# A change to a kernel

A Trainium2 kernel in Tile. Each change is traced through the code before it is run; then its result is given, and at the end why.

## The inputs

From the reference program:

~~~python
D_MODEL = 1024
BATCH = 1
SEQ = 512
DEPTH = 2
GRID_W = 64
CTX_LEN = 256
NORM_EPS = 1e-6
ATT_HEADS = 8
ATT_KV_HEADS = 2
HEAD_DIM = 64
ATT_WIDTH = ATT_HEADS * HEAD_DIM
KV_WIDTH = ATT_KV_HEADS * HEAD_DIM
ROPE_THETA = 10000.0
ROPE_FREQS = HEAD_DIM // 4
Q_BLOCK = 128
CONV_WIDTH = 512
POOL_WIDTH = 512
POOL_WINDOWS = (2, 4, 8, 16)
POOL_GROUP = POOL_WIDTH // 4
SSD_HEADS = 8
SSD_HEAD_DIM = 64
SSD_WIDTH = SSD_HEADS * SSD_HEAD_DIM
SSD_GROUPS = 2
SSD_STATE = 64
SSD_CHUNK = 128
SSD_CONV_CH = SSD_WIDTH + 2 * SSD_GROUPS * SSD_STATE
DT_MIN = 1e-3
DT_MAX = 1e-1
N_BRANCH = 4
BRANCH_WIDTH = 512
D_FF = 2816
IN_SPLITS = (ATT_WIDTH, KV_WIDTH, KV_WIDTH,
             CONV_WIDTH, CONV_WIDTH, CONV_WIDTH,
             POOL_WIDTH,
             SSD_WIDTH, SSD_CONV_CH, 2 * SSD_HEADS,
             N_BRANCH * D_MODEL)
IN_DIM = 768 + 1536 + 512 + 512 + 768 + 16 + 4096
kernel_name = "hybrid_parallel_gqa_conv_pool_ssd_adaln"
F32 = jnp.float32
~~~

The reference program's inputs, by name, type and shape:

~~~text
x: float32 [1, 512, 1024]
c: float32 [1, 1024]
ctx: float32 [1, 256, 1024]
c_ctx: float32 [1024]
w_mod: float32 [2, 1024, 6144]
b_mod: float32 [2, 6144]
norm_mix: float32 [2, 1024]
w_in: float32 [2, 1024, 8208]
q_norm: float32 [2, 64]
k_norm: float32 [2, 64]
conv_short: float32 [2, 3, 512]
pool_w: float32 [2, 4, 128, 128]
pool_scale: float32 [2, 512]
ssd_conv_w: float32 [2, 3, 768]
ssd_conv_b: float32 [2, 768]
ssd_dt_bias: float32 [2, 2, 8]
ssd_a_log: float32 [2, 2, 8]
ssd_d: float32 [2, 8]
ssd_norm: float32 [2, 512]
w_branch: float32 [2, 4, 512, 1024]
w_out: float32 [2, 1024, 1024]
norm_ffn: float32 [2, 1024]
w_up: float32 [2, 1024, 5632]
ffn_conv: float32 [2, 3, 5632]
w_down: float32 [2, 2816, 1024]
final_norm: float32 [1024]
~~~

## The kernel

This version passes the check below. Parts that the changes do not touch are left out, as marked.

~~~python
from itertools import chain
import numpy as np
import concourse.bass as bass
import concourse.tile as tile
from concourse import mybir
F32 = mybir.dt.float32
F32R = mybir.dt.float32r
I32 = mybir.dt.int32
AF = mybir.ActivationFunctionType
ALU = mybir.AluOpType
AX = mybir.AxisListType
P = 128
D = 1024
KD = 8
NL = 512
NX = 256
T = NL + NX
LAT = (0, NL)
CTX = (NL, NX)
EPS = 1e-6
WINDOWS = (2, 4, 8, 16)
NPAIR = 22
GROUPS = ((5, 5, 5, 7), (5, 5, 6, 6))
MT = {"q": 0, "k": 4, "v": 5, "bg": 6, "cg": 10, "u": 14, "pu": 18, "z": 22, "xbc": 26}
C_ID, C_ONE, C_LE, C_GE, C_GT, C_LT, C_EDGE = 0, 128, 256, 384, 512, 640, 768
C_N = 768 + 4 * 2 * 8
Q_NM, Q_NF, Q_CS, Q_FC, Q_XW, Q_XB, Q_PS, Q_SN, Q_BM = 0, 8, 16, 28, 160, 178, 184, 188, 192
Q_N = 192 + 48
R_QN, R_KN, R_DB, R_AL, R_SD = 0, 64, 128, 144, 160
R_N = 168
def drain(gen):
    for _ in gen:
        pass
def interleave(main, side):
    owed = 0.0
    for want in main:
        owed += want
        while owed > 0:
            got = next(side, None)
            if got is None:
                break
            owed -= got
def mixed(main, side, start, every):
    for i, cost in enumerate(main):
        yield cost
        if i >= start and (i - start) % every == 0:
            yield next(side, 0.0)
    yield from side
class Kernel:
    def __init__(self, tc, a, o):
        self.tc, self.nc, self.a, self.o = tc, tc.nc, a, o
    def tt(self, out, in0, in1, op, eng=None):
        return (eng or self.nc.vector).tensor_tensor(out=out, in0=in0, in1=in1, op=op)
    def stt(self, out, in0, scalar, in1, op0, op1):
        return self.nc.vector.scalar_tensor_tensor(out=out, in0=in0, scalar=scalar, in1=in1, op0=op0, op1=op1)
    def ts(self, out, in0, s1, op0, s2=None, op1=None, eng=None):
        kw = {} if op1 is None else {"op1": op1}
        (eng or self.nc.vector).tensor_scalar(out=out, in0=in0, scalar1=s1, scalar2=s2, op0=op0, **kw)
    def pool(self, name, side="left", space=None):
        kw = {} if space is None else {"space": space}
        cm = self.tc.tile_pool(name=name, bufs=1, side=side, reuse_waits="tile", **kw)
        p = cm.__enter__()
        self.cms[id(p)] = (cm, p)
        return p
    def close(self, *pools):
        for p in pools:
            self.cms.pop(id(p))[0].__exit__(None, None, None)
    def split(self, hi, lo, src):
        self.nc.scalar.copy(hi, src)
        return self.tt(lo, src, hi.bitcast(F32), ALU.subtract)
    def weights(self, src, n):
        self.turn += 1
        pool = self.wp if self.w2 is None or self.turn % 2 else self.w2
        wh = pool.tile([P, 1024], F32R, name="wh", tag="wh", bufs=2)
        wl = pool.tile([P, 1024], F32R, name="wl", tag="wl", bufs=2)
        return self.split_weights(src, n, wh, wl)
    def split_weights(self, src, n, wh, wl):
        raw = self.wp.tile([P, 1024], F32, name="wraw", tag="wraw", bufs=2)
        self.nc.sync.dma_start(out=raw[:, :n], in_=src)
        self.split(wh[:, :n], wl[:, :n], raw[:, :n])
        return wh, wl
    def banks(self, **bufs):
        if getattr(self, "psum", None) is not None:
            self.close(self.psum)
        self.bufs = bufs
        self.psum = self.pool("psum", space=bass.MemoryType.PSUM)
    def acc(self, n):
        return self.aux("mm", n, "mm")
    def aux(self, tag, n=512, name="aux", dt=F32):
        return self.psum.tile([P, 512], dt, name=name, tag=tag, bufs=self.bufs[tag])[:, :n]
    def mm(self, w, mov, segs):
        res = []
        for t0, n in segs:
            out = self.acc(n)
            for k in range(len(mov)):
                self.passes(out, w, mov, k, (t0, n))
            res.append((t0, n, out))
        return res
    def passes(self, out, w, mov, k, seg):
        t0, n = seg
        (wh, wl), (xh, xl) = w, mov[k]
        a, b = wh[:, k * P : (k + 1) * P], wl[:, k * P : (k + 1) * P]
        x0, x1 = xh[:, t0 : t0 + n], xl[:, t0 : t0 + n]
        self.nc.tensor.matmul(out, lhsT=a, rhs=x0, start=(k == 0), stop=False)
        self.nc.tensor.matmul(out, lhsT=a, rhs=x1, start=False, stop=False)
        self.nc.tensor.matmul(out, lhsT=b, rhs=x0, start=False, stop=(k == len(mov) - 1))
    def proj(self, l, mt, segs):
        if (l, mt) in self.early:
            return self.early.pop((l, mt))
        return self.mm(self.weights(self.a["w_in"][l, mt], 1024), self.h, segs)
    def transposes(self, src, tiles, exact=False, tag="b"):
        res = []
        for lo in range(0, tiles, 4):
            n = min(4, tiles - lo)
            tp = self.aux(tag, n * P, "tp", F32R if exact else F32)
            for j in range(n):
                self.nc.tensor.transpose(tp[:, j * P : (j + 1) * P], src(lo + j), self.identr if exact else self.ident)
            res.append((lo, n, tp.bitcast(F32)))
        return res
    def rsqrt(self, pool, src, shape, inv, tag):
        v = pool.tile(shape, F32, name="rs_v", tag=tag + "v", bufs=1)
        y = pool.tile(shape, F32, name="rs_y", tag=tag + "y", bufs=2)
        t = pool.tile(shape, F32, name="rs_t", tag=tag + "t", bufs=1)
        self.ts(v, src, inv, ALU.mult, EPS, ALU.add)
        yi = y.bitcast(I32)
        self.ts(yi, v.bitcast(I32), 1, ALU.logical_shift_right)
        self.ts(yi, yi, -1.0, ALU.mult, float(0x5F3759DF), ALU.add)
        for _ in range(3):
            self.tt(t, y, y, ALU.mult)
            self.stt(t, t, -0.5, v, ALU.mult, ALU.mult)
            self.stt(y, t, 1.5, y, ALU.add, ALU.mult)
        return y
    def rows_rstd(self, pool, chunks, n, inv, eng=None, rb=None, ss=None):
        nc = self.nc
        acc = pool.tile([P, NL], F32, name="nacc", tag="nacc", bufs=1)
        for k, src in enumerate(chunks):
            if k == 0:
                nc.scalar.activation(acc[:, :n], src, AF.Square)
            else:
                sq = pool.tile([P, NL], F32, name="nsq", tag="nsq", bufs=2)
                nc.scalar.activation(sq[:, :n], src, AF.Square)
                self.tt(acc[:, :n], acc[:, :n], sq[:, :n], ALU.add, eng)
        return self.row_scale(pool, acc, n, inv, rb, ss)
    def row_scale(self, pool, acc, n, inv, rb=None, ss=None):
        nc = self.nc
        nt = n // P
        if ss is None:
            ss = self.aux("c", nt, "nss")
        for i in range(nt):
            nc.tensor.matmul(ss[:, i : i + 1], lhsT=acc[:, i * P : (i + 1) * P], rhs=self.ones[:, 0:1], start=True, stop=True)
        y = self.rsqrt(pool, ss, [P, nt], inv, f"n{nt}")
        if rb is None:
            rb = self.aux("a", n, "rb")
        for i in range(nt):
            nc.tensor.transpose(rb[:, i * P : (i + 1) * P], y[:, i : i + 1].to_broadcast([P, P]), self.ident)
        return rb
    def x_rstd(self, pool, seg, eng=None, rb=None, ss=None):
        t0, n = seg
        return self.rows_rstd(pool, [self.x[:, k, t0 : t0 + n] for k in range(KD)], n, 1.0 / D, eng, rb, ss)
    def norm_chunk(self, pool, l, which, cond, seg, k, rb, dst):
        t0, n = seg
        t = pool.tile([P, NL], F32, name="nt", tag="nt", bufs=4)
        gs = self.gains[l, which][:, cond, k : k + 1]
        sh = self.mod[:, l, 3 * which, k, cond : cond + 1]
        self.stt(t[:, :n], self.x[:, k, t0 : t0 + n], gs, rb, ALU.mult, ALU.mult)
        hi, lo = (h[:, t0 : t0 + n] for h in dst[k])
        self.nc.scalar.activation(hi, t[:, :n], AF.Identity, bias=sh)
        self.stt(lo, t[:, :n], sh, hi.bitcast(F32), ALU.add, ALU.subtract)
    def norm_h(self, pool, l, which, cond, seg, dst):
        rb = self.x_rstd(pool, seg)
        for k in range(KD):
            self.norm_chunk(pool, l, which, cond, seg, k, rb, dst)
    def new_h(self):
        return [
            (
                self.hp.tile([P, T], F32R, name=f"hh{k}", tag=f"hh{k}", bufs=1),
                self.hp.tile([P, T], F32R, name=f"hl{k}", tag=f"hl{k}", bufs=1),
            )
            for k in range(KD)
        ]
    def first_norm(self):
        nc, a = self.nc, self.a
        xp = self.pool("x0", "right")
        self.x = xp.tile([P, KD, T], F32, name="x")
        pool = self.pool("n0", "right")
        cond = pool.tile([P, KD, 32], F32, name="cond32")
        nc.gpsimd.memset(cond, 0.0)
        nc.vector.tensor_copy(cond[:, :, 0:2], self.cond)
        def block(b):
            raw = pool.tile([P, KD, 512], F32, name="mraw0", tag="mraw0", bufs=4)
            for q in range(2):
                nc.sync.dma_start(out=raw[:, 4 * q : 4 * q + 4], in_=a["w_modm"][b, :, 4 * q : 4 * q + 4])
            raws.append(raw)
        def tokens(c):
            t0, m = (LAT, CTX)[c]
            for q in range(2):
                nc.sync.dma_start(out=self.x[:, 4 * q : 4 * q + 4, t0 : t0 + m], in_=a["x" if c == 0 else "ctx"][:, 4 * q : 4 * q + 4])
        raws = []
        order = "x0kc1v23"
# ... lines 200 to 207 left out
        rb = self.psum.tile([P, 2 * NL], F32, name="rb", tag="s", bufs=1)
        rbs = pool.tile([P, T], F32, name="rbs")
        def rstd(c):
            t0, m = (LAT, CTX)[c]
            acc = pool.tile([P, 2, NL], F32, name="nacc", tag="nacc", bufs=2)
            for q in range(2):
                sq = pool.tile([P, 4, NL], F32, name="nsq4", tag="nsq4", bufs=2)
                nc.scalar.activation(sq[:, :, :m], self.x[:, 4 * q : 4 * q + 4, t0 : t0 + m], AF.Square)
                if q == 0:
                    self.tt(acc[:, :, :m], sq[:, 0:2, :m], sq[:, 2:4, :m], ALU.add)
                else:
                    self.tt(sq[:, 0:2, :m], sq[:, 0:2, :m], sq[:, 2:4, :m], ALU.add)
                    self.tt(acc[:, :, :m], acc[:, :, :m], sq[:, 0:2, :m], ALU.add)
            self.tt(acc[:, 0, :m], acc[:, 0, :m], acc[:, 1, :m], ALU.add)
            self.row_scale(pool, acc[:, 0, :m], m, 1.0 / D, rb[:, t0 : t0 + m], self.aux("b", m // P, "nss"))
            nc.scalar.copy(rbs[:, t0 : t0 + m], rb[:, t0 : t0 + m])
        def chunks(c, js):
            seg = (LAT, CTX)[c]
            for j in js:
                self.norm_chunk(pool, 0, 0, c, seg, j, rbs[:, seg[0] : seg[0] + seg[1]], self.h)
            for (_, w), out in zip(early, outs):
                for k in js:
                    self.passes(out[c], w, self.h, k, seg)
        rstd(0)
        gains = self.gains[0, 0] = self.cp.tile([P, 2, KD], F32, name="gs", tag="gs00")
        outs = [[self.acc(m) for _, m in (LAT, CTX)] for _ in early]
        for b in range(4):
            rows = self.aux("b", P, "modrow")
            for k in range(KD):
                for i in range(4):
                    nc.tensor.matmul(rows[32 * i : 32 * i + 32, :], lhsT=cond[:, k], rhs=raws[b][:, k, i * P : (i + 1) * P], start=(k == 0), stop=(k == KD - 1))
            r = pool.tile([P, P], F32, name="mrow", tag="mrow", bufs=2)
            nc.vector.tensor_copy(r, rows)
            ps = self.aux("b", P, "modps")
            nc.tensor.transpose(ps, r, self.ident)
            j0 = 2 * b
            for p in range(2):
                q = Q_BM + p * KD + j0
                self.tt(self.mod[:, 0, p, j0 : j0 + 2], ps[:, 64 * p : 64 * p + 64].rearrange("p (j c) -> p j c", c=32)[:, :, 0:2], self.par[:, 0, q : q + 2][:, :, None].to_broadcast([P, 2, 2]), ALU.add)
            q = Q_NM + j0
            for c in range(2):
                self.stt(gains[:, c, j0 : j0 + 2], self.mod[:, 0, 1, j0 : j0 + 2, c], 1.0, self.par[:, 0, q : q + 2], ALU.add, ALU.mult)
            chunks(0, (j0, j0 + 1))
            if b == 0:
                rstd(1)
            else:
                chunks(1, (j0 - 2, j0 - 1))
        chunks(1, (6, 7))
        self.early = {(0, mt): [(t0, m, o) for o, (t0, m) in zip(out, (LAT, CTX))] for (mt, _), out in zip(early, outs)}
        self.close(pool, xp)
    def mod_steps(self, l, p, conds, pool, bufs=2):
        nc = self.nc
        acc = [pool.tile([P, D], F32, name=f"macc{c}", tag=f"macc{c}", bufs=1) for c in range(conds)]
        for k in range(KD):
            raw = pool.tile([P, 1024], F32, name="mraw", tag="mraw", bufs=bufs)
            nc.sync.dma_start(out=raw, in_=self.a["w_modk"][l, p, k])
            for c in range(conds):
                s = self.cond[:, k, c : c + 1]
                if k == 0:
                    self.ts(acc[c], raw, s, ALU.mult)
                else:
                    self.stt(acc[c], raw, s, acc[c], ALU.mult, ALU.add)
            yield 0.0
        for c in range(conds):
            for lo, n, tp in self.transposes(lambda j: acc[c][:, j * P : (j + 1) * P], KD):
                r = pool.tile([P, 4], F32, name="mred", tag="mred", bufs=2)
                nc.vector.tensor_reduce(out=r, in_=tp.rearrange("p (j q) -> p j q", q=P), axis=AX.X, op=ALU.add)
                q = Q_BM + p * KD + lo
                self.tt(self.mod[:, l, p, lo : lo + 4, c], r, self.par[:, l, q : q + 4], ALU.add)
            yield 0.0
    def mods(self, l, parts, conds, pool):
        for p in parts:
            yield from self.mod_steps(l, p, conds, pool)
    def mod_gains(self, l, which, conds):
        q = Q_NM if which == 0 else Q_NF
        self.gains[l, which] = self.cp.tile([P, 2, KD], F32, name="gs", tag=f"gs{l}{which}")
        for c in range(conds):
            self.stt(self.gains[l, which][:, c], self.mod[:, l, 3 * which + 1, :, c], 1.0, self.par[:, l, q : q + KD], ALU.add, ALU.mult)
    def rope_tables(self, l, off, pool):
        g = self.row[:, l, off : off + 64]
        ct = pool.tile([P, 8, 64], F32, name="ct", tag="ct", bufs=1)
        st = pool.tile([P, 8, 64], F32, name="st", tag="st", bufs=1)
        self.nc.sync.dma_start(out=ct, in_=self.a["rope"][0])
        self.nc.sync.dma_start(out=st, in_=self.a["rope"][1])
        self.tt(ct, ct, g[:, None, :].to_broadcast([P, 8, 64]), ALU.mult)
        for a in range(2):
            for b in range(2):
                d0, s0 = a * 32 + b * 16, a * 32 + (1 - b) * 16
                self.tt(st[:, :, d0 : d0 + 16], st[:, :, d0 : d0 + 16], g[:, None, s0 : s0 + 16].to_broadcast([P, 8, 16]), ALU.mult)
        return ct, st, g
    def token_major(self, l, mt, segs, ap_):
        raw = ap_.tile([P, T], F32, name="araw", tag="araw", bufs=1)
        n = 0
        for t0, m, ps in self.proj(l, mt, segs):
            self.nc.scalar.copy(raw[:, t0 : t0 + m], ps)
            n += m
        return self.transposes(lambda i: raw[:, i * P : (i + 1) * P], n // P)
    def heads_ready(self, l, mt, segs, tabs, ap_):
        nc = self.nc
        tok = ap_.tile([P, 12, 64], F32, name="atok", tag="atok", bufs=1)
        sq = ap_.tile([P, 12, 64], F32, name="asq", tag="atmp", bufs=2)
        h2 = 0
        for lo, m, tp in self.token_major(l, mt, segs, ap_):
            tpv = tp.rearrange("p (g d) -> p g d", d=64)
            h2 = 2 * (lo + m)
            nc.scalar.copy(tok[:, 2 * lo : h2], tpv)
            nc.scalar.activation(sq[:, 2 * lo : h2], tpv, AF.Square)
        ss = ap_.tile([P, 12], F32, name="ass", tag="ass", bufs=2)
        nc.vector.tensor_reduce(out=ss[:, :h2], in_=sq[:, :h2], axis=AX.X, op=ALU.add)
        r = self.rsqrt(ap_, ss[:, :h2], [P, h2], 1.0 / 64, f"a{h2}")
        self.tt(tok[:, :h2], tok[:, :h2], r[:, :, None].to_broadcast([P, h2, 64]), ALU.mult)
        ct, st, g = tabs
        b = ap_.tile([P, 12, 64], F32, name="ab", tag="atmp", bufs=2)
# ... lines 321 to 327 left out
        if h2 > 8:
            self.tt(tok[:, 8:h2], tok[:, 8:h2], g[:, None, :].to_broadcast([P, h2 - 8, 64]), ALU.mult)
        return tok, h2 // 2
    def attn_keys(self, l, ap_):
# ... lines 332 to 334 left out
        tok, _ = self.heads_ready(l, MT["k"], segs, tabs, ap_)
# ... lines 336 to 338 left out
        for g in range(2):
            kT = ap_.tile([P, 2, T], F32R, name=f"kT{g}", tag=f"kT{g}", bufs=1)
            stk = ap_.tile([P, 6, 2, 2, 64], F32R, name="stk", tag="stk", bufs=1)
# ... lines 342 to 346 left out
            for part in range(2):
                for i0, m, tp in self.transposes(lambda i: stk[:, i, part].rearrange("p a d -> p (a d)"), 6, exact=True):
                    nc.scalar.copy(kT[:, part, i0 * P : (i0 + m) * P], tp)
            self.kT.append(kT)
        self.v = ap_.tile([P, 6, 2, 2, 64], F32R, name="vst", tag="vst", bufs=1)
        for lo, m, tp in self.token_major(l, MT["v"], segs, ap_):
            tpv = tp.rearrange("p (t g d) -> p t g d", g=2, d=64)
            for g in range(2):
                self.split(self.v[:, lo : lo + m, g, 0], self.v[:, lo : lo + m, g, 1], tpv[:, :, g])
        yield 6.0
    def attn_query(self, l, pair, segs, tabs, ap_):
# ... lines 358 to 360 left out
        stk = ap_.tile([P, 6, 2, 2, 64], F32R, name="stk", tag="stk", bufs=1)
        for h in range(2):
            hi = stk[:, :nt, h, 0]
            nc.scalar.mul(hi, tk[:, :, h], -0.125)
            self.stt(stk[:, :nt, h, 1], tk[:, :, h], -0.125, hi.bitcast(F32), ALU.mult, ALU.subtract)
        yield None
        qT = ap_.tile([P, 2, T if nt > 4 else NL], F32R, name="qT", tag="qT", bufs=2)
        for h in range(2):
            for i0, m, tp in self.transposes(lambda i: stk[:, i, h].rearrange("p a d -> p (a d)"), nt, exact=True):
                nc.scalar.copy(qT[:, h, i0 * P : (i0 + m) * P], tp)
        yield qT, nt
    def attn_core(self, pair, qT, nt, ap_):
        nc = self.nc
        g = pair // 2
        aT = ap_.tile([P, T], F32, name="aT", tag="aT", bufs=1)
        for i in range(nt):
# ... lines 377 to 380 left out
            pt = [ap_.tile([P, 6, 2, P], F32R, name=f"pt{j}", tag=f"pt{j}", bufs=2) for j in range(2)]
            for h in range(2):
                sc = self.psum.tile([P, 2 * NL], F32, name="s", tag="s", bufs=self.bufs["s"])
# ... lines 384 to 387 left out
                mn = ap_.tile([P, 1], F32, name="mn", tag="mn", bufs=4)
                nc.vector.tensor_reduce(out=mn, in_=sv, axis=AX.X, op=ALU.min)
                pr = ap_.tile([P, T], F32, name="pr", tag="pr", bufs=2)
                rs = ap_.tile([P, 2], F32, name="rs", tag="rsum", bufs=4)
                nc.scalar.activation(pr[:, :keys], sv, AF.Exp, scale=-1.0, bias=mn, accum_out=rs[:, 0:1])
                nc.vector.reciprocal(rs[:, 1:2], rs[:, 0:1])
                nc.scalar.mul(pr[:, :keys], pr[:, :keys], rs[:, 1:2])
                for c0, m, tp in self.transposes(lambda c: pr[:, c * P : (c + 1) * P], nk):
                    self.split(pt[0][:, c0 : c0 + m, h], pt[1][:, c0 : c0 + m, h], tp.rearrange("p (c q) -> p c q", q=P))
            ov = self.aux("b", 256, "ov")
            for j in range(2):
# ... lines 399 to 407 left out
            lo = ap_.tile([P, P], F32, name="olo", tag="olo", bufs=1)
# ... lines 409 to 414 left out
        n = nt * P
        nc.sync.dma_start(out=self.bout[0][:, pair, :n], in_=aT[:, :n])
    def attention(self, l, segs, ap_):
        yield from self.attn_keys(l, ap_)
        tabs = self.rope_tables(l, R_QN, ap_)
        ahead = self.attn_query(l, 0, segs, tabs, ap_)
# ... lines 421 to 431 left out
    def conv3(self, out, src, w, col, step, bias=None):
        nc = self.nc
        w0, w1, w2 = (w[:, col + i * step : col + i * step + 1] for i in range(3))
        for t0, n, s in src:
            o = out[:, t0 : t0 + n]
            if bias is None:
                nc.scalar.activation(o, s, AF.Copy, scale=w1)
            else:
                nc.scalar.activation(o, s, AF.Identity, scale=w1, bias=bias)
            self.stt(o[:, 1:n], s[:, 0 : n - 1], w0, o[:, 1:n], ALU.mult, ALU.add)
            self.stt(o[:, 0 : n - 1], s[:, 1:n], w2, o[:, 0 : n - 1], ALU.mult, ALU.add)
    def short_conv(self, l, c, segs, bp):
        nc = self.nc
        n = sum(s[1] for s in segs)
        cu = bp.tile([P, n + 32], F32, name="cu", tag="b0", bufs=2)
        cost = 0.0102 * n
        for t0, m, ps in self.proj(l, MT["cg"] + c, segs):
            nc.scalar.copy(cu[:, t0 : t0 + m], ps)
        yield cost
        src = []
        for t0, m, ps in self.proj(l, MT["u"] + c, segs):
            self.tt(cu[:, t0 : t0 + m], cu[:, t0 : t0 + m], ps, ALU.mult)
            src.append((t0, m, cu[:, t0 : t0 + m]))
        yield cost
        cv = bp.tile([P, n + 32], F32, name="cv", tag="b1", bufs=2)
        self.conv3(cv, src, self.par[:, l, Q_CS : Q_CS + 12], c, 4)
        for t0, m, ps in self.proj(l, MT["bg"] + c, segs):
# ... lines 459 to 461 left out
    def pool_branch(self, l, g, segs, bp):
# ... lines 463 to 465 left out
        u = bp.tile([P, n + 32], F32, name="pu", tag="b0", bufs=2)
        nc.gpsimd.memset(u[:, 0:8], 0.0)
        off, where = 8, []
        for t0, m, ps in self.proj(l, MT["pu"] + g, segs):
# ... lines 470 to 473 left out
        s = bp.tile([P, n + 32], F32, name="ps_", tag="b1", bufs=2)
# ... lines 475 to 487 left out
        ph = bp.tile([P, n + 32], F32R, name="ph", tag="b0", bufs=2)
        pl = bp.tile([P, n + 32], F32R, name="pl", tag="b1", bufs=2)
# ... lines 490 to 492 left out
        out = bp.tile([P, n + 32], F32, name="pout", tag="b0", bufs=2)
        for t0, m, ps in self.mm(self.weights(self.a["pool_w"][l, g], 128), [(ph, pl)], segs):
# ... lines 495 to 497 left out
    def dt_weights(self, l):
        wdt = self.cp.tile([P, KD, 16], F32, name="wdt", tag="wdt", bufs=1)
        self.nc.sync.dma_start(out=wdt, in_=self.a["w_dt"][l])
        self.wd = self.cp.tile([P, KD, 2, 16], F32R, name="wd", tag="wd", bufs=1)
        self.split(self.wd[:, :, 0], self.wd[:, :, 1], wdt)
    def ssd_prep(self, l, segs, sp, bp):
# ... lines 504 to 506 left out
        dT = bp.tile([32, T], F32, name="dT", tag="b0", bufs=2)
# ... lines 508 to 513 left out
        tp = self.aux("mm", 192, "dtp")
        for i in range(6):
            nc.tensor.transpose(tp[:, i * 32 : (i + 1) * 32], dT[:, i * P : (i + 1) * P], self.ident[:32, :32])
        dd = sp.tile([P, 6, 2, 16], F32, name="dd", tag="dd", bufs=1)
        nc.scalar.copy(dd, tp.rearrange("p (t a c) -> p t a c", a=2, c=16))
        sh = [P, 6, 16]
        def small(name, shape=sh, dt=F32):
            return sp.tile(shape, dt, name=name, tag=name, bufs=1)
# ... lines 522 to 525 left out
        nc.scalar.activation(u, u, AF.Exp, scale=-1.0)
# ... lines 527 to 556 left out
        self.xs = sp.tile([P, 6, 512], F32, name="xs", tag="xs", bufs=1)
        self.bT = sp.tile([P, T], F32, name="bT", tag="bT", bufs=1)
        self.bt = sp.tile([P, 6, P], F32, name="bt", tag="bt", bufs=1)
        self.cT = sp.tile([P, T], F32, name="cT", tag="cT", bufs=1)
        def token_copies(i, c):
            for lo, m, tp in self.transposes(lambda j: c[:, j * P : (j + 1) * P], 6, tag="mm"):
                dst = self.bt[:, lo : lo + m] if i == 4 else self.xs[:, lo : lo + m, i * P : (i + 1) * P]
                nc.scalar.mul(dst, tp.rearrange("p (t c) -> p t c", c=P), 0.5)
        late = []
        for i in (5, 4, 0, 1, 2, 3):
            sg = segs if i == 5 else full
            n = sum(s[1] for s in sg)
            c = bp.tile([P, T], F32, name="xc", tag="b0", bufs=2)
            self.conv3(c, self.proj(l, MT["xbc"] + i, sg), self.par[:, l, Q_XW : Q_XW + 18], i, 6, bias=self.par[:, l, Q_XB + i : Q_XB + i + 1])
            t = bp.tile([P, T], F32, name="xt", tag="b1", bufs=2)
# ... lines 572 to 586 left out
    def ssd_z(self, l, segs, bp):
        nc = self.nc
        for i in range(4):
            n = sum(s[1] for s in segs)
            g = bp.tile([P, n + 32], F32, name="zg", tag="b0", bufs=2)
            t = bp.tile([P, n + 32], F32, name="zt", tag="b1", bufs=2)
            for t0, m, ps in self.proj(l, MT["z"] + i, segs):
                nc.scalar.activation(t[:, t0 : t0 + m], ps, AF.Tanh, scale=0.5)
                self.stt(g[:, t0 : t0 + m], t[:, t0 : t0 + m], 1.0, ps, ALU.add, ALU.mult)
            nc.sync.dma_start(out=self.zkeep[:, i, :n], in_=g[:, :n])
            yield 0.0102 * n
    def early_gates(self, l, b, js, segs, bp):
        nc = self.nc
        n = sum(s[1] for s in segs)
        for j in js:
            self.kept.add((l, b, j))
            t = bp.tile([P, n + 32], F32, name="eg", tag="b1", bufs=2)
            for t0, m, ps in self.mm(self.weights(self.a["w_gate"][l, b, j], 1024), self.h, segs):
                nc.scalar.activation(t[:, t0 : t0 + m], ps, AF.Tanh, scale=0.5)
            nc.sync.dma_start(out=self.gkeep[:, b, j, :n], in_=t[:, :n])
            yield 0.0102 * n
    def heads(self, ap):
        return ap.rearrange("p (h d) -> p h d", d=64)
    def bc(self, ap):
        return ap[:, :, None].to_broadcast([P, ap.shape[1], 64])
    def ssd_chunk(self, l, c, sp):
# ... lines 613 to 620 left out
        for d, m in ((0, C_LE), (1, C_GE)):
            t = sp.tile([P, 2, P], F32, name=f"cbm{d}", tag=f"cbm{d}", bufs=1)
# ... lines 623 to 625 left out
        tw = sp.tile([P, 8, P], F32, name="tw", tag="tw", bufs=1)
# ... lines 627 to 631 left out
        for g in range(2):
            e = self.aux("a", 512, "e")
            n = 0
            for d, m in ((0, C_LE), (1, C_GE)):
                for src in (self.ah, self.al):
                    pm = sp.tile([P, 4, P], F32R, name="pm", tag="pm", bufs=2)
# ... lines 638 to 641 left out
            es = sp.tile([P, 4, P], F32, name="es", tag="es", bufs=2)
# ... lines 643 to 650 left out
    def ssd_dir(self, l, d, with_ctx, sp):
# ... lines 652 to 654 left out
        for n, c in enumerate(order):
            if hs is not None and (with_ctx or c < 4):
                yo = self.aux("a", 512, "yo")
                nc.tensor.matmul(yo, lhsT=self.cT[:, c * P : (c + 1) * P], rhs=hs, start=True, stop=True)
                t = sp.tile([P, 512], F32, name="yot", tag="es", bufs=2)
# ... lines 660 to 664 left out
            xe = sp.tile([P, 512], F32, name="xe", tag="xe", bufs=1)
# ... lines 666 to 668 left out
            new = sp.tile([P, 512], F32, name="hs", tag=f"hs{d}", bufs=2)
            nc.gpsimd.memset(new, 0.0)
            for g in range(2):
                r, q = slice(64 * g, 64 * g + 64), slice(256 * g, 256 * g + 256)
                if hs is None:
                    nc.vector.tensor_copy(new[r, q], st[r, q])
                else:
                    dec = self.ex[r, 4 + d, c, 4 * g : 4 * g + 4]
                    self.tt(new[r, q].rearrange("p (h e) -> p h e", e=64), hs[r, q].rearrange("p (h e) -> p h e", e=64), dec[:, :, None].to_broadcast([64, 4, 64]), ALU.mult)
                    self.tt(new[r, q], new[r, q], st[r, q], ALU.add)
            hs = new
            yield
    def ssd_main(self, l, with_ctx, yp, sp):
        self.y = yp.tile([P, 6, 512], F32, name="y_", tag="y_", bufs=1)
        for c in (4, 5, 0, 1, 2, 3) if with_ctx else range(4):
            self.ssd_chunk(l, c, sp)
            yield 10.0
        for _ in zip(*[self.ssd_dir(l, d, with_ctx, sp) for d in range(2)]):
            yield 9.0
    def ssd_gate(self, l, segs, sp):
# ... lines 689 to 691 left out
        for i in range(4):
            g = sp.tile([P, T], F32, name=f"gt{i}", tag=f"gt{i}", bufs=1)
            nc.sync.dma_start(out=g[:, :n], in_=self.zkeep[:, i, :n])
            gt.append(g)
        for i in range(4):
            for lo, m, tp in self.transposes(lambda j: self.y[:, j, i * P : (i + 1) * P], n // P):
                g = gt[i][:, lo * P : (lo + m) * P]
                self.stt(g, g, 0.5, tp, ALU.mult, ALU.mult)
            yield 3.0
        for t0, m in segs:
            rb = self.rows_rstd(sp, [g[:, t0 : t0 + m] for g in gt], m, 1.0 / 512)
            for i in range(4):
                g = gt[i][:, t0 : t0 + m]
                self.stt(g, g, self.par[:, l, Q_SN + i : Q_SN + i + 1], rb, ALU.mult, ALU.mult)
            yield 12.0
        for i in range(4):
            nc.sync.dma_start(out=self.bout[3][:, i, :n], in_=gt[i][:, :n])
    def merge(self, l, b, first, segs, mp, hip=None):
        nc = self.nc
        n = sum(s[1] for s in segs)
        def gate(j):
            t = mp.tile([P, n], F32, name="gt", tag="gt", bufs=3)
            if (l, b, j) in self.kept:
                nc.sync.dma_start(out=t, in_=self.gkeep[:, b, j, :n])
                return t
            for t0, m, ps in self.mm(self.weights(self.a["w_gate"][l, b, j], 1024), self.h, segs):
                nc.scalar.activation(t[:, t0 : t0 + m], ps, AF.Tanh, scale=0.5)
            return t
        t = gate(0)
        yield 0.0102 * n
        mov = []
        for k in range(4):
            raw = mp.tile([P, n], F32, name="braw", tag="braw", bufs=1)
            nc.sync.dma_start(out=raw, in_=self.bout[b][:, k, :n])
            hi = mp.tile([P, n], F32R, name="bh", tag="bo", bufs=8)
            lo = mp.tile([P, n], F32R, name="bl", tag="bo", bufs=8)
            self.split(hi, lo, raw)
            mov.append((hi, lo))
        for j in range(KD):
            ahead = gate(j + 1) if j < KD - 1 else None
            if first:
                self.ym.append(mp.tile([P, n], F32, name=f"ym{j}", tag=f"ym{j}", bufs=1))
            for t0, m, ps in self.mm(self.weights(self.a["w_branch"][l, b, j], 512), mov, segs):
                y, g = self.ym[j][:, t0 : t0 + m], t[:, t0 : t0 + m]
                if first:
                    self.stt(y, g, 1.0, ps, ALU.add, ALU.mult)
                else:
                    self.stt(g, g, 1.0, ps, ALU.add, ALU.mult)
                    self.mark = self.tt(y if hip is None else g, y, g, ALU.add)
            if hip is not None:
                hi = hip.tile([P, n], F32R, name="yhi", tag="yhi", bufs=8)
                lo = mp.tile([P, n], F32R, name="ylo", tag=f"ym{j}", bufs=1)
                nc.scalar.mul(hi, t, 0.5)
                self.stt(lo, t, 0.5, hi.bitcast(F32), ALU.mult, ALU.subtract)
                self.yh.append((hi, lo))
            t = ahead
            yield (0.0153 if ahead is not None else 0.0051) * n
    def resid(self, l, part, j, res):
        for t0, n, ps in res:
            c = 1 if t0 >= NL else 0
            x = self.x[:, j, t0 : t0 + n]
            ins = self.stt(x, ps, self.mod[:, l, part, j, c : c + 1], x, ALU.mult, ALU.add)
        return ins
    def out_proj(self, l, halves, after):
        for part in halves:
            for j in range(KD):
                self.resid(l, 2, j, self.mm(self.weights(self.a["w_out"][l, j], 1024), self.yh, part))
            for seg in part:
                after(seg)
    def ffn(self, l, segs, halves, fp, beside, before_last, after):
        nc = self.nc
        n = sum(s[1] for s in segs)
        fc = self.par[:, l, Q_FC : Q_FC + 132]
        cvs = {}
        def up(i):
            p, half = divmod(i, 2)
            cvs[i] = fp.tile([P, n], F32, name="fc", tag="ft", bufs=7)
            w = self.weights(self.a["w_up"][l, p, half], 1024)
            self.conv3(cvs[i], self.mm(w, self.h, segs[::-1] if i < 3 else segs), fc, half * NPAIR + p, 44)
        p0 = 0
        for cnt in GROUPS[l]:
            act = []
            for p in range(p0, p0 + cnt):
# ... lines 775 to 777 left out
                t = fp.tile([P, n], F32, name="fth", tag="ft", bufs=7)
                g, v = cvs.pop(2 * p), cvs.pop(2 * p + 1)
                nc.scalar.activation(t, g, AF.Tanh, scale=0.5)
                self.stt(g, t, 1.0, g, ALU.add, ALU.mult)
                self.stt(g, g, 0.5, v, ALU.mult, ALU.mult)
                hi = fp.tile([P, n], F32R, name="ah", tag="fh", bufs=8)
                lo = fp.tile([P, n], F32R, name="al", tag="fl", bufs=8)
                ins = self.split(hi, lo, g)
                act.append((hi, lo))
                with self.tc.issue_after(ins.ins):
                    next(beside, None)
            last = p0 + cnt == NPAIR
            if last:
# ... lines 791 to 794 left out
            for hs in halves if last else [segs]:
                for j in range(KD):
# ... lines 797 to 799 left out
                    elif last and l == 1:
                        if j < 2:
                            w = self.weights(src, m)
                        else:
                            k = j - 2
                            wh = self.hp.tile([P, T], F32R, name="wh", tag=f"hh{k}", bufs=1)
                            wl = self.hp.tile([P, T], F32R, name="wl", tag=f"hl{k}", bufs=1)
# ... lines 807 to 811 left out
                    if not last:
                        with self.tc.issue_after(ins.ins):
                            for _ in range(2):
                                next(beside, None)
                if last:
                    for seg in hs:
                        after(seg)
            p0 += cnt
    def run(self):
        nc, a = self.nc, self.a
        self.cms = {}
        self.w2, self.turn = None, 0
        self.cp = cp = self.pool("const")
        self.hp = self.pool("h")
        self.wp = self.pool("w")
        self.banks(mm=4, s=1, b=2)
        dp = self.pool("spill", space=bass.MemoryType.DRAM)
        self.bout = [dp.tile([P, 4, T], F32, name=f"bout{b}") for b in range(4)]
        self.zkeep = dp.tile([P, 4, T], F32, name="zkeep")
        self.gkeep = dp.tile([P, 4, KD, T], F32, name="gkeep")
        self.kept = set()
        self.xkeep = dp.tile([P, KD, NL], F32, name="xkeep")
        self.const = cp.tile([P, C_N], F32, name="const")
        self.par = cp.tile([P, 2, Q_N], F32, name="par")
        self.fin = cp.tile([P, KD], F32, name="fin")
        self.row = cp.tile([P, 2, R_N], F32, name="row")
        self.cond = cp.tile([P, KD, 2], F32, name="cond")
        self.mod = cp.tile([P, 2, 6, KD, 2], F32, name="mod")
        self.maskr = cp.tile([P, 256], F32R, name="maskr")
        self.identr = cp.tile([P, P], F32R, name="identr")
        nc.scalar.dma_start(out=self.cond, in_=a["cond"])
        nc.scalar.dma_start(out=self.const, in_=a["const"])
        nc.scalar.dma_start(out=self.par, in_=a["par"])
        self.ident = self.const[:, C_ID : C_ID + P]
        self.ones = self.const[:, C_ONE : C_ONE + P]
        ct = cp.tile([P, KD, 2], F32, name="condt")
        nc.scalar.activation(ct, self.cond, AF.Tanh, scale=0.5)
        self.stt(ct, ct, 1.0, self.cond, ALU.add, ALU.mult)
        self.ts(self.cond, ct, 0.5, ALU.mult)
        self.gains = {}
        self.h = self.new_h()
        self.first_norm()
        self.dt_weights(0)
        nc.sync.dma_start(out=self.row, in_=a["row"][None].to_broadcast([P, 2, R_N]))
        nc.sync.dma_start(out=self.fin, in_=a["fin"])
        nc.scalar.copy(self.maskr, self.const[:, C_GT : C_GT + 256])
        nc.scalar.copy(self.identr, self.ident)
        for l in range(2):
            self.layer(l)
        for cm, _ in reversed(list(self.cms.values())):
            cm.__exit__(None, None, None)
    def layer(self, l):
# ... lines 864 to 867 left out
        halves2 = ((CTX,), (LAT,)) if ctxo else (((0, 256),), ((256, 256),))
        conds = 2 if ctxo else 1
        n = sum(s[1] for s in segs)
        dprep = self.pool("dprep", "right")
# ... lines 872 to 877 left out
        prep = self.ssd_prep(l, segs, dprep, bp)
        side = mixed(chain(prep, *pools, *convs), self.ssd_z(l, segs, bp), 12, 2)
        interleave(self.attention(l, segs, ap_), side)
        drain(side)
# ... lines 882 to 887 left out
        self.banks(mm=3, a=2, b=2, c=1)
        side = chain(*(self.merge(l, b, i == 0, segs, mp) for i, b in enumerate((1, 2, 0))))
        next(side)
        interleave(self.ssd_main(l, ctxo, yp, sp), side)
        self.close(sp)
        gp = self.pool("dgate", "right")
        interleave(self.ssd_gate(l, segs, gp), side)
        self.close(gp, yp, dprep)
        xp = self.pool("x", "right")
        self.x = xp.tile([P, KD, n], F32, name="x")
        if ctxo:
            nc.sync.dma_start(out=self.x[:, :, 0:NL], in_=self.a["x"])
            nc.sync.dma_start(out=self.x[:, :, NL:T], in_=self.a["ctx"])
        else:
            nc.sync.dma_start(out=self.x, in_=self.xkeep)
        if l == 1:
            self.w2 = self.pool("w2", "right")
        hip = self.pool("yh")
        self.yh = []
        if ctxo:
            modp = self.pool("mod", "right")
            beside = self.mods(l, (2, 3, 4, 5), conds, modp)
        for _ in chain(side, self.merge(l, 3, False, segs, mp, hip)):
            if ctxo:
                with self.tc.issue_after(self.mark.ins):
                    for _ in range(3):
                        next(beside, None)
        if ctxo:
            drain(beside)
            self.close(modp)
        self.mod_gains(l, 1, conds)
        np_ = self.pool("n", "right")
        h2 = self.new_h()
        def after(seg):
            self.norm_h(np_, l, 1, 1 if seg == CTX else 0, seg, h2)
        self.out_proj(l, halves, after)
        self.close(hip, mp)
        self.h = h2
        fp = self.pool("ff")
        if l == 0:
            modp = self.pool("mod")
            beside = chain(self.mods(1, (0, 1), 2, modp), self.mods(1, (2, 3, 4, 5), 1, modp))
            h1 = []
            def before_last():
                drain(beside)
                self.mod_gains(1, 0, 2)
                self.dt_weights(1)
                h1.extend(self.new_h())
            def after(seg):
                if seg == LAT:
                    nc.sync.dma_start(out=self.xkeep, in_=self.x[:, :, 0:NL])
                self.norm_h(np_, 1, 0, 1 if seg == CTX else 0, seg, h1)
            self.ffn(l, segs, halves2, fp, beside, before_last, after)
            self.h = h1
            self.close(modp)
        else:
            def after(seg):
                t0, n = seg
                rb = self.x_rstd(np_, seg)
                for k in range(KD):
                    x = self.x[:, k, t0 : t0 + n]
                    self.stt(x, x, self.fin[:, k : k + 1], rb, ALU.mult, ALU.mult)
                    if k % 2:
                        nc.sync.dma_start(out=self.o["out"][:, k - 1 : k + 1, t0 : t0 + n], in_=self.x[:, k - 1 : k + 1, t0 : t0 + n])
            self.ffn(l, segs, halves2, fp, iter(()), lambda: None, after)
        self.close(fp, np_)
        if l == 1:
            self.close(self.w2)
        self.close(xp)
def _feat(v, n):
    v = np.asarray(v)
    v = v.reshape(v.shape[:-1] + (n, P))
    return np.moveaxis(v, -1, 0)
def _tiles(w, nk, nm):
    w = np.asarray(w)
    w = w.reshape(w.shape[0], nk, P, nm, P).transpose(0, 3, 2, 1, 4)
    return np.ascontiguousarray(w).reshape(w.shape[0], nm, P, nk * P)
def _constants():
    c = np.zeros((P, C_N), np.float32)
# ... lines 967 to 980 left out
    inv = np.power(f32(10000.0), -np.arange(16, dtype=f32) / f32(16)).astype(f32)
    t = np.arange(NL)
    ang = np.stack([(t // 64).astype(f32)[:, None] * inv, (t % 64).astype(f32)[:, None] * inv], 1)
    cos, sin = np.cos(ang.astype(np.float64)).astype(f32), np.sin(ang.astype(np.float64)).astype(f32)
    cs = np.stack([cos, cos], 2).reshape(NL, 64)
    sn = np.stack([-sin, sin], 2).reshape(NL, 64)
    rope = np.stack([cs, sn]).reshape(2, 4, P, 1, 64)
    rope = np.broadcast_to(rope, (2, 4, P, 2, 64)).transpose(0, 2, 1, 3, 4).reshape(2, P, 8, 64)
    return c, np.ascontiguousarray(rope)
def layout(inp):
    i = {k: np.asarray(v) for k, v in inp.items()}
    a = {}
    a["x"] = np.ascontiguousarray(i["x"][0].T.reshape(KD, P, NL).transpose(1, 0, 2))
    a["ctx"] = np.ascontiguousarray(i["ctx"][0].T.reshape(KD, P, NX).transpose(1, 0, 2))
    a["cond"] = np.ascontiguousarray(np.stack([i["c"][0].reshape(KD, P), i["c_ctx"].reshape(KD, P)], 0).transpose(2, 1, 0))
    a["const"], a["rope"] = _constants()
    par = [
        _feat(i["norm_mix"], 8),
        _feat(i["norm_ffn"], 8),
        _feat(i["conv_short"], 4).reshape(P, 2, 12),
        _feat(i["ffn_conv"], 44).reshape(P, 2, 132),
        _feat(i["ssd_conv_w"], 6).reshape(P, 2, 18),
        _feat(i["ssd_conv_b"], 6),
        _feat(i["pool_scale"], 4),
        _feat(i["ssd_norm"], 4),
        _feat(i["b_mod"], 48),
    ]
    a["par"] = np.ascontiguousarray(np.concatenate(par, -1))
    a["fin"] = np.ascontiguousarray(_feat(i["final_norm"], 8))
    a["row"] = np.ascontiguousarray(np.concatenate([i["q_norm"], i["k_norm"], i["ssd_dt_bias"].reshape(2, 16), i["ssd_a_log"].reshape(2, 16), i["ssd_d"]], -1))
    w = i["w_in"]
    a["w_in"] = _tiles(w[:, :, :4096], 8, 32)
    a["w_dt"] = np.ascontiguousarray(w[:, :, 4096:4112].reshape(2, KD, P, 16).transpose(0, 2, 1, 3))
    a["w_gate"] = _tiles(w[:, :, 4112:], 8, 32).reshape(2, 4, 8, P, 1024)
    a["w_branch"] = _tiles(i["w_branch"].reshape(8, 512, 1024), 4, 8).reshape(2, 4, 8, P, 512)
    a["pool_w"] = np.ascontiguousarray(i["pool_w"])
    a["w_out"] = _tiles(i["w_out"], 8, 8)
    a["w_up"] = np.ascontiguousarray(_tiles(i["w_up"], 8, 44).reshape(2, 2, 22, P, 1024).transpose(0, 2, 1, 3, 4))
    a["w_down"] = _tiles(i["w_down"], 22, 8)
    m = i["w_mod"]
    a["w_modm"] = np.ascontiguousarray(m[0, :, : 2 * D].reshape(KD, P, 2, 4, 256).transpose(3, 1, 0, 2, 4)).reshape(4, P, KD, 512)
    a["w_modk"] = np.ascontiguousarray(m.reshape(2, KD, P, 6, D).transpose(0, 3, 1, 2, 4))
    return a
def kernel(**inputs):
    import concourse.bacc as bacc
    from concourse.bass_utils import run_bass_kernel_spmd
    arrays = layout(inputs)
    nc = bacc.Bacc("TRN2", target_bir_lowering=False, num_devices=1)
    a = {k: nc.dram_tensor(k, v.shape, mybir.dt.from_np(v.dtype), kind="ExternalInput").ap() for k, v in arrays.items()}
    o = {"out": nc.dram_tensor("out", (P, KD, NL), F32, kind="ExternalOutput").ap()}
    with tile.TileContext(nc, schedule_with_timeline_sim=True) as tc:
        Kernel(tc, a, o).run()
    r = run_bass_kernel_spmd(nc, [arrays], core_ids=[0])
    out = np.asarray(r.results[0]["out"])
    return np.ascontiguousarray(out.transpose(2, 1, 0)).reshape(1, NL, D)
~~~

## The check

Each version is built for the chip and then run in the instruction-level simulator with its race detector on. The run must end, and the outputs must be finite and agree with the reference within bounds. A version can fail by a data race, a semaphore race, a deadlock, NaN or inf, wrong values, a read of memory that it has not written, or a refusal by the build. The simulator fills memory that was never written with NaN and refuses most reads of bytes that still belong to an earlier tile. Tile gives a tile its slot at its first write; tiles of one tag take their slots in the order in which the code first writes them, while other ready work may be reordered; a deadlock over slots is found when the kernel is built.

## Change 1, to the kernel above

~~~diff
--- before.py
+++ after.py
@@ -254,30 +254,35 @@
                 chunks(1, (j0 - 2, j0 - 1))
         chunks(1, (6, 7))
         self.early = {(0, mt): [(t0, m, o) for o, (t0, m) in zip(out, (LAT, CTX))] for (mt, _), out in zip(early, outs)}
+        c2, t2 = (pool.tile([P, 2, NL], F32, name="c2", tag="nacc", bufs=2)[:2].rearrange("p a b -> p (a b)") for _ in range(2))
+        nc.sync.dma_start(out=c2, in_=a["condrow"])
+        nc.scalar.activation(t2, c2, AF.Tanh, scale=0.5)
+        self.stt(c2, t2, 1.0, c2, ALU.add, ALU.mult)
+        nc.sync.dma_start(out=self.ckeep, in_=c2)
         self.close(pool, xp)
-    def mod_steps(self, l, p, conds, pool, bufs=2):
-        nc = self.nc
-        acc = [pool.tile([P, D], F32, name=f"macc{c}", tag=f"macc{c}", bufs=1) for c in range(conds)]
-        for k in range(KD):
-            raw = pool.tile([P, 1024], F32, name="mraw", tag="mraw", bufs=bufs)
-            nc.sync.dma_start(out=raw, in_=self.a["w_modk"][l, p, k])
-            for c in range(conds):
-                s = self.cond[:, k, c : c + 1]
-                if k == 0:
-                    self.ts(acc[c], raw, s, ALU.mult)
-                else:
-                    self.stt(acc[c], raw, s, acc[c], ALU.mult, ALU.add)
+    def mod_steps(self, l, p, conds, pool, parts):
+        nc = self.nc
+        w = self.crow.shape[-1] // parts
+        res = pool.tile([P, KD, parts, 2], F32, name="mres", tag="mres", bufs=2)
+        for j in range(KD):
+            for h in range(parts):
+                raw = pool.tile([P, w], F32, name="mraw", tag="mraw", bufs=parts + 1)
+                nc.sync.dma_start(out=raw, in_=self.a["w_modt"][l, p, j, :, h * w : (h + 1) * w])
+                for c in reversed(range(conds)):
+                    t = raw if c == 0 else pool.tile([P, w], F32, name="mprod", tag="mprod", bufs=1)
+                    self.tt(t, raw, self.crow[:, c, h * w : (h + 1) * w], ALU.mult)
+                    nc.scalar.activation(t, t, AF.Copy, scale=0.5, accum_out=res[:, j, h, c : c + 1])
             yield 0.0
-        for c in range(conds):
-            for lo, n, tp in self.transposes(lambda j: acc[c][:, j * P : (j + 1) * P], KD):
-                r = pool.tile([P, 4], F32, name="mred", tag="mred", bufs=2)
-                nc.vector.tensor_reduce(out=r, in_=tp.rearrange("p (j q) -> p j q", q=P), axis=AX.X, op=ALU.add)
-                q = Q_BM + p * KD + lo
-                self.tt(self.mod[:, l, p, lo : lo + 4, c], r, self.par[:, l, q : q + 4], ALU.add)
-            yield 0.0
-    def mods(self, l, parts, conds, pool):
-        for p in parts:
-            yield from self.mod_steps(l, p, conds, pool)
+        for h in range(1, parts):
+            self.tt(res[:, :, 0], res[:, :, 0], res[:, :, h], ALU.add)
+        q = Q_BM + p * KD
+        self.tt(self.mod[:, l, p, :, :conds], res[:, :, 0, :conds], self.par[:, l, q : q + KD][:, :, None].to_broadcast([P, KD, conds]), ALU.add)
+    def mod_rows(self, pool, conds):
+        self.crow = pool.tile([P, conds, D], F32, name="crow")
+        self.nc.sync.dma_start(out=self.crow, in_=self.ckeep[None, :conds].to_broadcast([P, conds, D]))
+    def mods(self, l, ps, conds, pool, parts):
+        for p in ps:
+            yield from self.mod_steps(l, p, conds, pool, parts)
     def mod_gains(self, l, which, conds):
         q = Q_NM if which == 0 else Q_NF
         self.gains[l, which] = self.cp.tile([P, 2, KD], F32, name="gs", tag=f"gs{l}{which}")
@@ -829,6 +834,7 @@
         self.bout = [dp.tile([P, 4, T], F32, name=f"bout{b}") for b in range(4)]
         self.zkeep = dp.tile([P, 4, T], F32, name="zkeep")
         self.gkeep = dp.tile([P, 4, KD, T], F32, name="gkeep")
+        self.ckeep = dp.tile([2, D], F32, name="ckeep")
         self.kept = set()
         self.xkeep = dp.tile([P, KD, NL], F32, name="xkeep")
         self.const = cp.tile([P, C_N], F32, name="const")
@@ -906,7 +912,8 @@
         self.yh = []
         if ctxo:
             modp = self.pool("mod", "right")
-            beside = self.mods(l, (2, 3, 4, 5), conds, modp)
+            self.mod_rows(modp, 2)
+            beside = self.mods(l, (2, 3, 4, 5), conds, modp, 2)
         for _ in chain(side, self.merge(l, 3, False, segs, mp, hip)):
             if ctxo:
                 with self.tc.issue_after(self.mark.ins):
@@ -926,7 +933,8 @@
         fp = self.pool("ff")
         if l == 0:
             modp = self.pool("mod")
-            beside = chain(self.mods(1, (0, 1), 2, modp), self.mods(1, (2, 3, 4, 5), 1, modp))
+            self.mod_rows(modp, 2)
+            beside = chain(self.mods(1, (0, 1), 2, modp, 2), self.mods(1, (2, 3, 4, 5), 1, modp, 2))
             h1 = []
             def before_last():
                 drain(beside)
@@ -1019,7 +1027,8 @@
     a["w_down"] = _tiles(i["w_down"], 22, 8)
     m = i["w_mod"]
     a["w_modm"] = np.ascontiguousarray(m[0, :, : 2 * D].reshape(KD, P, 2, 4, 256).transpose(3, 1, 0, 2, 4)).reshape(4, P, KD, 512)
-    a["w_modk"] = np.ascontiguousarray(m.reshape(2, KD, P, 6, D).transpose(0, 3, 1, 2, 4))
+    a["w_modt"] = np.ascontiguousarray(m.transpose(0, 2, 1)).reshape(2, 6, KD, P, D)
+    a["condrow"] = np.ascontiguousarray(np.concatenate([i["c"], i["c_ctx"][None]], 0))
     return a
 def kernel(**inputs):
     import concourse.bacc as bacc
~~~

### Trace

1. The hunks in order.
- `first_norm`: adds `c2`, `t2` (tag `nacc`, bufs 2, pool `n0`, viewed as [2, 1024]), a load of `condrow`, a Tanh, an `stt`, a store to DRAM `ckeep`.
- `mod_steps`: rewritten. New `res` [P, 8, parts, 2] (tag `mres`, bufs 2), `raw` [P, w] (`mraw`, bufs parts+1), `mprod` (bufs 1). The PE transposes, PSUM tag `b`, `macc` and `mred` go. A fold loop over `res` and a final add into `self.mod`.
- `mod_rows`: `crow` [P, conds, 1024], a broadcast load from `ckeep`. `mods` gains `parts`.
- `run`: `ckeep` [2, 1024] in the DRAM pool.
- `layer`, first site: `mod_rows(modp, 2)`, then `mods(l, (2,3,4,5), conds, modp, 2)`.
- `layer`, second site: `mod_rows(modp, 2)`, then `mods(1, (0,1), 2, ...)` and `mods(1, (2,3,4,5), 1, ...)`.
- `layout`: `w_modt` [2, 6, 8, 128, 1024] replaces `w_modk`; new `condrow` [2, 1024].

2. Do `c2` and `t2` get slots? Tag `nacc` has two slots of [P, 2, 512] fp32. They held `acc` of `rstd(0)` and `rstd(1)`, last read by the `row_scale` matmuls, which are traced earlier. `c2` is first written by the DMA and `t2` by the Tanh, and both are live at the `stt`: two tiles in two slots. No earlier reader depends on `c2`, so no cycle forms. The view `[:2].rearrange("p a b -> p (a b)")` is contiguous, 1024 elements, and the DMA fills all of it. Both SBUF inputs of the `stt` start at partition 0.

3. Values of `ckeep`. `stt(c2, t2, 1.0, c2, add, mult)` gives (tanh(c/2)+1)·c, which is 2·silu(c). In `run` the factor 0.5 came from `self.ts(self.cond, ct, 0.5, ALU.mult)`; here it comes from `scale=0.5` in the Copy activation. `condrow` row 0 is `c` (shape [1, 1024]) and row 1 is `c_ctx`, the same order as `a["cond"]`. `ckeep` is a pool tile, written in `first_norm` before either `mod_rows` is traced, so the read follows the write as for `zkeep`.

4. Layout of `w_modt`. `m` is [2, 1024, 6144]; after the transpose, output column p·1024 + j·128 + partition is the row, and the input feature lies along the free axis. The old code reduced transposed block j into `mod[:, l, p, j, c]` with partition = column within block j. The new code sums `raw[partition, d]·crow[c, d]` over d into `res[:, j, h, c]`: the same element. The bias `par[:, l, q : q + KD]` with `q = Q_BM + p * KD` matches; for p = 5 it is columns 232 to 239 of `Q_N` = 240.

5. Inner loop with parts = 2: `w = 1024 // 2 = 512`; h = 0 covers features 0:512, h = 1 covers 512:1024. With conds = 2, `reversed(range(2))` runs c = 1 first, writing `mprod` and leaving `raw` intact, then c = 0 overwrites `raw` in place. The order is right. `mprod` has one slot and its activation is the last access before the next write. `mraw` has three slots of 2 KiB, each freed by its own c = 0 activation. Trips j = 0, 4 and 7 behave alike, so neither tag can block.

6. New operands. The `tt` reads `raw` and `crow`, both SBUF, fp32, partition 0. The activation is `AF.Copy` with an immediate scale and an fp32 [P, 1] `accum_out`. The Trainium skill, page "ScalarE activation tables: per-element evaluation and per-set limits", says the accumulator output works the same whichever table is read, and also notes that Copy gets its own operand handling in the compiler back end. Whether the build accepts Copy with an accumulator output is not decided by the printed lines; a refusal stays possible. ScalarE neighbours (`split` copies, gate Tanh) touch other tiles.

7. Space, bytes per partition in `modp`. Old: `macc` 2×4096, `mraw` 2×4096, `mred` small: about 16.4 KiB. New: `crow` 8192, `mraw` 3×2048 = 6144, `mprod` 2048, `mres` 2×128 = 256: 16640 bytes, about the same as before. The full total cannot be formed from the printed pools. PSUM use falls.

8. Removed blocks. The transposes and their waits on PSUM tag `b` go. The readers of `self.mod` still follow `drain(beside)` in trace order at both sites. The yields drop from 8 + conds to 8 per part, and the fold for part p is traced at the next `next(beside)`. Lines 791 to 794 of `ffn` are left out; the printed `before_last` drains first.

9. The fold at the first site. `conds = 2 if ctxo else 1`, and this site runs only under `if ctxo`, so conds = 2. The loop writes `res[:, j, h, c]` for j 0..7, h 0..1, c 0..1: all 32 columns. `self.tt(res[:, :, 0], res[:, :, 0], res[:, :, h], ALU.add)` reads [P, 8, 2] at h = 0 and h = 1, all written. The same holds for `mods(1, (0, 1), 2, ...)`.

10. The fold with conds = 1, in `self.mods(1, (2, 3, 4, 5), 1, modp, 2)`. `res` is still [P, 8, 2, 2]. The c loop runs c = 0 only, so only `res[:, j, h, 0:1]` is written: 16 of 32 columns. Does the fold read the others? `res[:, :, 0]` and `res[:, :, h]` carry no `:conds` slice, so both include c = 1. Only the last line has `res[:, :, 0, :conds]`. There is no memset of `res`.

11. What lies in those bytes. In the second `modp`, `mres` has two slots. The tiles for p = 0 and p = 1 take them and write every column. The tile for p = 2 reuses a slot at its first write, `res[:, 0, 0, 0:1]`. Column c = 1 of that slot was last written under the earlier `res` tile, by its activations and its fold. The fold for (l = 1, p = 2) reads `res[:, 0..7, 0, 1]` and `res[:, 0..7, 1, 1]`, bytes this tile never wrote. The check states that most such reads are refused. Those columns would not reach `self.mod`, so the fault is the read itself and not a NaN or a wrong value. Parts 3, 4 and 5 repeat it.

12. Weighing. A build refusal of Copy with `accum_out`, or of space, would come first, but no printed line shows either. Steps 2 to 9 show no race, deadlock or wrong value. The read in steps 10 and 11 happens on every schedule, during the layer-0 `ffn`, when the fold for layer 1, part 2 runs. The forecast is a refused read of bytes that still hold an earlier tile's data.

Verdict before the run: it reads memory that it has not written, or goes out of bounds (chance of passing: 7 in 100).

### Result

The version read memory that it had not written, or went out of bounds.

~~~text
RuntimeError: Attempt to read data for sbuf tensor mres_10809 (id: 1337) accessed memory that's potentially conflicting with
  - mres_9740 (line 266, 
~~~

## Trying a fix

Steps 10 and 11 found this fault. The refused tensor `mres_10809` is a `res` tile, and `mres_9740`, whose creation line is given as 266 before the message is cut, is likely the earlier tile of that slot. With `conds` 1 the fold needs the `:conds` bound that the last line already carries.

~~~diff
--- before.py
+++ after.py
@@ -275,5 +275,5 @@
             yield 0.0
         for h in range(1, parts):
-            self.tt(res[:, :, 0], res[:, :, 0], res[:, :, h], ALU.add)
+            self.tt(res[:, :, 0, :conds], res[:, :, 0, :conds], res[:, :, h, :conds], ALU.add)
         q = Q_BM + p * KD
         self.tt(self.mod[:, l, p, :, :conds], res[:, :, 0, :conds], self.par[:, l, q : q + KD][:, :, None].to_broadcast([P, KD, conds]), ALU.add)
~~~

With `:conds` on all three operands, the fold for parts 2 to 5 of layer 1 reads only the columns that the `accum_out` writes filled; with `conds` 2 nothing changes. The slices keep three dimensions, [P, 8, 1] or [P, 8, 2]. No tile, slot or byte is added. The build already passed and layer 0 ran, so Copy with an accumulator was accepted. What remains is a wrong value that the refusal hid, which steps 3 to 5 argue against. Chance of passing: 93 in 100.

The patched version passed the check.

The run confirms that bounding the fold by `:conds` cures the fault: the unwritten columns are no longer read. It was not run on a chip. No order is added and nothing of the change is given up; the printed code shows no other read of the unwritten columns of `res`. The forecast's "layer 0 ran" is false: the refused fold is traced inside layer 0's `ffn`, so layer 0 had not finished; that the run had reached the simulator is enough to show that the build accepted the Copy.

## Why change 1 failed

The deciding rule is the check's: most reads of bytes that still belong to an earlier tile are refused, even where the result is later dropped. Before the change, `mod_steps` made one `macc` tile for each condition in `range(conds)` and wrote it whole, so none of its columns lacked a writer.

Only the checker objects: the add is elementwise, and the last line takes `res[:, :, 0, :conds]`, so by the code the stale column never reaches `self.mod`. On a chip: not run.

The trace in hindsight. The forecast was right. Step 10 decided it by noting that the fold's operands "carry no `:conds` slice", and step 11 followed the read to the reused `mres` slot. One figure is false: step 7 puts the old pool at "about 16.4 KiB", but 4·4096 = 16384 bytes is 16 KiB and `mred` adds only 2·32 bytes; its conclusion, about the same as the new 16640 bytes, stands. The doubt of step 6 is settled: the build accepted `AF.Copy` with `accum_out`, since the run reached the simulator, and the patched version keeps that line and passes. The space doubt of steps 7 and 12 is settled the same way; 8192 + 6144 + 2048 + 256 = 16640 recounts correctly. Step 8 rested partly on left-out lines of `ffn` and said so. Step 11's choice of part 2 agrees with the code, though the message names no part.

To carry over. When a tile is sized for the largest count and a loop writes only `range(conds)` of it, check at the call with the smallest count that every later read of that tile stays inside what was written, by the same slice or after a fill of the whole tile. In a reused slot, the unwritten part can still belong to an earlier tile, and most reads of it are refused even if the values are later dropped; memory that was never written is filled with NaN by the simulator.
